# A change to a kernel

A Trainium2 kernel in raw Bass. Each change is traced through the code before it is run; then its result is given, and at the end why.

## The inputs

From the reference program:

~~~python
D_MODEL = 1024
BATCH = 1
SEQ = 1024
DEPTH = 1
CHUNK = 64
PLE_DIM = 256
NORM_EPS = 1e-6
NEG_INF = -1e30
GLA_HEADS = 4
GLA_DK = 128
GLA_DV = 256
GLA_GATE_RANK = 16
GLA_GATE_TEMP = 16.0
SWA_Q_HEADS = 16
SWA_KV_HEADS = 4
SWA_GROUP = SWA_Q_HEADS // SWA_KV_HEADS
SWA_HEAD_DIM = 64
SWA_WINDOW = 128
SWA_WINDOW_CHUNKS = SWA_WINDOW // CHUNK
PEER_HEADS = 8
PEER_NKEYS = 128
PEER_EXPERTS = PEER_NKEYS * PEER_NKEYS
PEER_QDIM = 256
PEER_HALF = PEER_QDIM // 2
PEER_TOPK = 16
PEER_TOKEN_BLOCK = 128
IN_SIZES = (GLA_HEADS * GLA_DK, GLA_HEADS * GLA_DK, GLA_HEADS * GLA_DV, GLA_HEADS * GLA_DV, GLA_GATE_RANK,
            SWA_Q_HEADS * SWA_HEAD_DIM, SWA_KV_HEADS * SWA_HEAD_DIM, SWA_KV_HEADS * SWA_HEAD_DIM)
IN_OFFSETS = tuple(sum(IN_SIZES[:i + 1]) for i in range(len(IN_SIZES) - 1))
IN_WIDTH = sum(IN_SIZES)
kernel_name = 'hybrid_gla_swa_peer_block'
_drawn_inputs = setup_inputs
def setup_inputs(seed: int = 0) -> dict:
    key = jax.random.key(seed)
    ks = jax.random.split(key, 24)
    f32 = jnp.float32
    L = DEPTH
    D = D_MODEL
    def nrm(k, shape, scale):
        return jax.random.normal(k, shape, f32) * scale
    def gain(k, shape):
        return 1.0 + 0.02 * jax.random.normal(k, shape, f32)
    return {
        'x': nrm(ks[0], (BATCH, SEQ, D), 1.0),
        'p': nrm(ks[1], (DEPTH, BATCH, SEQ, PLE_DIM), 1.0),
        'norm_mix': gain(ks[2], (L, D)),
        'w_in': nrm(ks[3], (L, D, IN_WIDTH), D ** -0.5),
        'w_gla_a2': nrm(ks[4], (L, GLA_GATE_RANK, GLA_HEADS * GLA_DK), GLA_GATE_RANK ** -0.5),
        'b_gla_a': 1.0 + nrm(ks[5], (L, GLA_HEADS * GLA_DK), 0.1),
        'gla_onorm': gain(ks[6], (L, GLA_DV)),
        'swa_sinks': nrm(ks[7], (L, SWA_Q_HEADS), 0.5),
        'w_gla_out': nrm(ks[8], (L, GLA_HEADS * GLA_DV, D), (GLA_HEADS * GLA_DV) ** -0.5),
        'w_swa_out': nrm(ks[9], (L, SWA_Q_HEADS * SWA_HEAD_DIM, D), (SWA_Q_HEADS * SWA_HEAD_DIM) ** -0.5),
        'w_branch_gate': nrm(ks[10], (L, D, 2 * D), D ** -0.5),
        'b_branch_gate': nrm(ks[11], (L, 2 * D), 0.02),
        'w_out': nrm(ks[12], (L, D, D), D ** -0.5),
        'norm_ffn': gain(ks[13], (L, D)),
        'peer_wq': nrm(ks[14], (L, D, PEER_HEADS * PEER_QDIM), D ** -0.5),
        'peer_subkeys': nrm(ks[15], (L, 2, PEER_NKEYS, PEER_HALF), PEER_HALF ** -0.5),
        'peer_u': nrm(ks[16], (L, PEER_EXPERTS, D), D ** -0.5),
        'peer_v': nrm(ks[17], (L, PEER_EXPERTS, D), 0.2),
        'norm_ple': gain(ks[18], (L, D)),
        'w_ple_gate': nrm(ks[19], (L, D, D), D ** -0.5),
        'w_ple_proj': nrm(ks[20], (L, PLE_DIM, D), PLE_DIM ** -0.5),
        'norm_final': gain(ks[21], (D,)),
    }
def setup_inputs(seed=0):
    import zlib
    import numpy as np
    out = dict(_drawn_inputs(seed))
    spreads = {}
    factors = {'norm_mix': 3.431,
     'b_gla_a': 2.963,
     'gla_onorm': 16.121,
     'swa_sinks': 64.0,
     'b_branch_gate': 8.0,
     'norm_ffn': 34.016,
     'norm_ple': 64.0,
     'norm_final': 7.544}
    for name, (base, spread) in spreads.items():
        noise = np.random.default_rng([zlib.crc32(name.encode()), seed]).standard_normal(out[name].shape)
        drawn = base * np.exp(spread * noise) if base else spread * noise
        out[name] = __import__('jax').numpy.asarray(drawn.astype(out[name].dtype))
    for name, factor in factors.items():
        out[name] = (out[name] * factor).astype(out[name].dtype)
    return out
~~~

## The kernel

This version passes the check below. Parts that the changes do not touch are left out, as marked.

~~~python
from contextlib import ExitStack
import numpy as np
import concourse.bass as bass
from concourse import mybir
ALU = mybir.AluOpType
ACT = mybir.ActivationFunctionType
AX = mybir.AxisListType
F32 = mybir.dt.float32
U32 = mybir.dt.uint32
P = 128
D = 1024
KT = D // P
SEQ = 1024
NTILE = SEQ // P
CHUNK = 64
EPS = 1e-6
GH, GDK, GDV, GRANK, GTEMP = 4, 128, 256, 16, 16.0
QH, KVH, HD = 16, 4, 64
GROUP = QH // KVH
BAND = 3 * CHUNK
FAR = 1e33
NH, NK, TOPK = 8, 128, 16
NHEAD = NTILE * NH
LOW = -3.0e38
SEGS = (1, 2, 2, 2, 1)
NSEG = len(SEGS)
TT = max(SEGS)
SEG = TT * P
AT = [sum(SEGS[:s]) for s in range(NSEG)]
PW = 256
RS = 3
DS = 3
TK = 11
NS = 10
HB = 2
STEPS = TOPK // 2
ROWS = NHEAD * TOPK
END = NHEAD * STEPS
PER_TILE = NH * STEPS
AHEAD = 2 * STEPS
ODD = tuple(range(1, TOPK, 2))
ON_PE = [(), ODD, ODD, ODD, ODD, ODD, ODD, ODD]
SPARE = 6
IS_PE = [at % TOPK in ON_PE[at // (NH * TOPK)] and at % (NH * TOPK) >= SPARE for at in range(ROWS)]
PE_UPTO, DVE_UPTO = [0], [0]
for _at in range(ROWS):
    PE_UPTO.append(PE_UPTO[-1] + IS_PE[_at])
    DVE_UPTO.append(DVE_UPTO[-1] + (not IS_PE[_at]))
GROUPS = ((0, 1), (2, 3), (4, 5), (6,), (7,))
HOST = {0: 2, 1: 3, 2: 4}
GUEST = {h: q for q, h in HOST.items()}
TAIL = ["T0", "T1", "pg0", "pg1", "pg2", "pg3", "pp", "T2"]
TILES_BY = [sum(len(g) for g in GROUPS[:q]) for q in range(len(GROUPS) + 1)]
def tiles_in(s, n):
    return len(GROUPS[s]) if n in TAIL else SEGS[s]
def front_names(s):
    tt = SEGS[s]
    names = ["nx", "hT0", "hT1", "ga", "gk0", "gk1", "la", "gv0", "gv1", "gv2", "gv3", "gq0", "gq1", "u0",
             "gr0", "gr1", "gr2", "gr3", "o0", "sk", "sv", "t0"]
    names += {1: ["sq0", "sq1", "lg0", "sq2", "ex0", "sq3", "va0", "bgg0", "lg1", "bgg1", "ex1", "glo0", "va1", "bgg2",
                  "glo1", "bgg3", "glo2", "bgs0", "glo3"],
              2: ["sq0", "o1", "sq1", "sq2", "t1", "sq3", "lg0", "bgg0", "ex0", "bgg1", "va0", "glo0", "lg1", "bgg2",
                  "ex1", "glo1", "va1", "bgg3", "lg2", "glo2", "ex2", "bgs0", "va2", "lg3", "glo3", "ex3", "bgs1",
                  "va3"],
              3: ["sq0", "o1", "sq1", "t1", "o2", "sq2", "t2", "lg0", "sq3", "ex0", "bgg0", "va0", "lg1", "bgg1",
                  "ex1", "glo0", "va1", "lg2", "bgg2", "ex2", "glo1", "va2", "lg3", "bgg3", "ex3", "glo2", "va3",
                  "lg4", "bgs0", "ex4", "va4", "lg5", "glo3", "ex5", "bgs1", "va5"]}[tt]
    names += (["bgs1"] if tt == 1 else []) + ["swo0", "bgs2", "swo1", "bgs3", "swo2", "swo3",
                                                     "wo0", "wo1", "wo2", "wo3", "rt", "hb0", "hb1", "wq0", "wq1"]
    if s in GUEST:
        names += ["T0", "wq2", "T1", "wq3", "pg0", "wq4", "pg1", "wq5", "pg2", "wq6", "pg3", "wq7", "pp", "wq8", "T2"]
    else:
        names += [f"wq{j}" for j in range(2, NH + 1)]
    return names
PIECES = ([f"{w}{c}" for w, n in (("gk", 2), ("gv", 4), ("gq", 2), ("gr", 4)) for c in range(n)] + ["sk", "sv"]
          + [f"{w}{c}" for w, n in (("sq", 4), ("bgg", 4), ("glo", 4), ("bgs", 4), ("swo", 4), ("wo", 4), ("wq", NH),
                                    ("pg", 4)) for c in range(n)] + ["pp"])
BEHIND = {"hT0": "nx", "la": "ga", "u0": "la", "o0": "u0", "t0": "o0", "o1": "t0", "t1": "o1", "o2": "t1", "t2": "o2",
          "T1": "T0", "T2": "pp", "wo0": "swo3", "rt": "wo3", "hb0": "rt", "bgg2": "glo0", "bgg3": "glo1",
          "bgs0": "glo2", "bgs1": "glo3", "bgs2": "swo0", "bgs3": "swo1", "swo2": "swo0", "swo3": "swo1",
          "glo2": "glo0", "glo3": "glo1"}
BEHIND.update({f"ex{b}": f"lg{b}" for b in range(2 * TT)})
BEHIND.update({f"va{b}": f"ex{b}" for b in range(2 * TT)})
BEHIND.update({f"lg{b + 1}": f"va{b}" for b in range(2 * TT - 1)})
def plan():
    found = []
    for s in range(NSEG):
        names = [(GUEST[s] if n in TAIL else s, n) for n in front_names(s)]
        last = [n for _, n in names].index("wq1")
        due = PER_TILE * AT[s] - AHEAD - 2
        begin = found[-1][0] + 1 if found else due - last
        at = {}
        for i, (of, n) in enumerate(names):
            step = begin + i * (due - begin) // last if i <= last else due + i - last
            step = max([step, *list(at.values())[-1:], at.get(BEHIND.get(n), step - 1) + 1])
            at[n] = step
            found.append((step, of, n))
    for q, tiles in enumerate(GROUPS):
        if q not in HOST:
            begin = max(found[-1][0] + 1, PER_TILE * (tiles[-1] + 1) + 4)
            found += [(begin + i, q, n) for i, n in enumerate(TAIL)]
    return found
PLAN = plan()
FIRST, LAST = PLAN[0][0], PLAN[-1][0] + 1
STEP_OF = {(s, n): at for at, s, n in PLAN}
AT_STEP = {}
for _at, _s, _n in PLAN:
    AT_STEP.setdefault(_at, []).append((_s, _n))
def feature_banks(tt):
    return [(0, 1)] if 2 * tt * P <= 512 else [(0,), (1,)]
def token_banks(tt):
    return [tuple(range(t, min(t + 2, tt))) for t in range(0, tt, 2)]
def bank_uses(s, n):
    tt = tiles_in(s, n)
# ... lines 115 to 136 left out
def has_vector_part(s, n):
    if n[:2] == "wq":
        return n != "wq0"
    return n in ("nx", "ga", "la", "u0", "o0", "o1", "o2", "T0", "pp", "T2", "wo3", "rt") or (
        n in ("t0", "t1") and int(n[1]) + 1 < SEGS[s]) or n[:2] in ("lg", "ex") or n[:3] in ("glo", "swo")
# ... lines 142 to 146 left out
LOADS = [((s, n), n, USES_END[s, n] - (len(token_banks(SEGS[s])) if n[:2] == "wq" and n != "wq0" else 0))
         for _, s, n in PLAN if n in PIECES]
BATCHES = [sum(2 * t for t in SEGS[:s]) for s in range(NSEG + 1)]
def seg_of(i):
    return max(s for s in range(NSEG) if AT[s] <= i)
class Count:
    def __init__(self):
        self.n = 0
    def next(self):
        self.n += 1
        return self.n
def build(nc, a, out):
    with ExitStack() as ctx:
        def sb(name, shape, dt=F32):
            return ctx.enter_context(nc.sbuf_tensor(name, shape, dt))
        def ps(name, shape):
            return ctx.enter_context(nc.psum_tensor(name, shape, F32))
        def sem(name):
            return ctx.enter_context(nc.semaphore(name))
        def dram(name, shape):
            return nc.dram_tensor(name, shape, F32, kind="Internal").ap()
# ... lines 168 to 191 left out
        def by_feature_tile(b):
            return b[:].rearrange("p (f n) -> p f n", f=KT)
        def by_token_tile(b):
            return b[:].rearrange("p (t n) -> p t n", t=TT)
        hT = by_feature_tile(bufA)
        x1 = by_token_tile(bufA)
        x2 = by_token_tile(bufA)
        gr = by_token_tile(bufB)
        yglT = bufB[:].rearrange("p (t f n) -> p f t n", t=TT, f=KT)
        h2 = by_token_tile(bufB)
# ... lines 202 to 209 left out
        tp = by_token_tile(bufQ)
        HALF = 512 * TT
# ... lines 212 to 226 left out
        junk = bufX[:, 2048:3072]
# ... lines 228 to 233 left out
        stat_h = sb("stat_h", [P, 3, TT])
        stat_t = sb("stat_t", [P, 3, 2 * TT])
# ... lines 236 to 253 left out
        gexp = sb("gexp", [P, 4, TOPK])
        gsum = sb("gsum", [P, 4, 1])
        ginv = sb("ginv", [P, 2, 1])
        dots = sb("dots", [P, 3, TOPK])
# ... lines 258 to 285 left out
        share_step = sem("share_step")
# ... lines 287 to 291 left out
        gelu_done = sem("gelu_done")
        wts_done = sem("wts_done")
# ... lines 294 to 306 left out
        CONST_READY = 16 * len(consts)
        SETUP = 5
# ... lines 309 to 312 left out
        def vector_done(eng, now, s, n):
            assert STEP_OF[s, n] < STEP_OF[now], (now, s, n)
            eng.wait_ge(vec_done, VEC_ORDER[s, n])
        def last_batch(s):
            return 2 * SEGS[s] - 1
        block = ctx.enter_context(nc.Block())
        @block.sync
        def _(sp):
            def tiles(t, s):
                return t[AT[s]:AT[s] + SEGS[s]].rearrange("t p d -> p t d")
            def x_rows(s):
                return x_t[:, AT[s]:AT[s] + SEGS[s], :]
            loaded = Count()
            def weights_for(n):
                while loaded.n < len(LOADS) and STEP_OF[LOADS[loaded.n][0]] <= n:
                    m = loaded.next() - 1
                    _, name, _ = LOADS[m]
                    if m >= RS:
                        sp.wait_ge(bank_full, LOADS[m - RS][2])
                    sp.dma_start(slab[:, m % RS, :], a["slabs"][PIECES.index(name)]).then_inc(slab_in[m % RS], 16)
            def after_stage(at, s, n):
                if at == 1 and n == "bgs3":
                    sp.wait_ge(bank_full, USES_END[s, "bgs3"])
                    sp.dma_start(x1[:, 0:SEGS[s], :], x_rows(s)).then_inc(xres_in, 16)
                if at == 2 and n == "swo3":
                    sp.wait_ge(vec_done, VEC_ORDER[s, "swo3"])
                    sp.dma_start(g_ffn, a["g_ffn"].partition_broadcast(P)).then_inc(gffn_in, 16)
                if at == 2 and n == "wo3":
                    sp.wait_ge(vec_done, VEC_ORDER[s, "wo3"])
                    sp.dma_start(tiles(x1_d, s), x1[:, 0:SEGS[s], :]).then_inc(x1_out, 16)
                if at == 2 and n == "rt":
                    sp.wait_ge(vec_done, VEC_ORDER[s, "rt"])
                    sp.dma_start(tiles(h_d, s), h2[:, 0:SEGS[s], :]).then_inc(h_out, 16)
                if at == 1 and n == f"wq{NH}" and s + 1 < NSEG:
                    sp.wait_ge(bank_full, USES_END[s, n])
                    sp.dma_start(xs[:, 0:SEGS[s + 1], :], x_rows(s + 1)).then_inc(x_in, 16)
                if at == 0 and n == "T0":
# ... lines 350 to 356 left out
                    for t in tiles_of:
                        sp.wait_ge(x2_out[t % 2], 16 * (t // 2 + 1))
                    sp.dma_start(x2[:, 0:tt, :], x2_d[t0:t0 + tt].rearrange("t p d -> p t d")).then_inc(x2_in, 16)
                    if s in HOST:
                        sp.wait_ge(bank_full, USES_END[HOST[s], f"va{last_batch(HOST[s])}"])
                    sp.dma_start(tpT[:, :, 0:tt * P], a["pT"][:, :, t0 * P:(t0 + tt) * P]).then_inc(tp_in, 16)
                    sp.dma_start(g_fin, a["g_fin"].partition_broadcast(P)).then_inc(gfin_in, 16)
                if at == 2 and n == "T2":
                    sp.wait_ge(vec_done, VEC_ORDER[s, "T2"])
                    t0, tt = GROUPS[s][0], len(GROUPS[s])
                    sp.dma_start(out_t[:, t0:t0 + tt, :], x2[:, 0:tt, :]).then_inc(tail_out, 16)
            sp.dma_start(xs[:, 0:SEGS[0], :], x_rows(0)).then_inc(x_in, 16)
            for dst, src in consts:
                sp.dma_start(dst, src).then_inc(const_in, 16)
            for n in range(FIRST, LAST + 3):
                i, at = divmod(n + 10, PER_TILE)
                if at == 0 and 0 <= i < NTILE:
                    sp.wait_ge(x1_out, 16 * (seg_of(i) + 1))
                    if i >= 2:
                        sp.wait_ge(x2_out[i % 2], 16 * (i // 2))
                    sp.dma_start(acc[:, i % 2, :], x1_d[i]).then_inc(acc_in[i % 2], 16)
                i, at = divmod(n + (10 if HB > 1 else 0), PER_TILE)
                if at == 0 and 0 <= i < NTILE:
                    sp.wait_ge(h_out, 16 * (seg_of(i) + 1))
                    if i >= HB:
                        sp.wait_ge(dot_done, (i - HB + 1) * NH * TOPK)
                    sp.dma_start(hbuf[:, i % HB, :], h_d[i]).then_inc(h_in[i % HB], 16)
                i, at = divmod(n - 3, PER_TILE)
                if at == 0 and 1 <= i <= NTILE:
                    sp.wait_ge(x2_done, i)
                    sp.dma_start(x2_d[i - 1], acc[:, (i - 1) % 2, :]).then_inc(x2_out[(i - 1) % 2], 16)
# ... lines 388 to 409 left out
        def _(pe):
# ... lines 411 to 413 left out
            def bank_for():
                n = used.next() - 1
                if n >= 2:
                    pe.wait_ge(emptied, n - 1)
                return bank[:, n % 2, :]
            def emptied_through(s, n):
                pe.wait_ge(emptied, USES_END[s, n])
            def next_piece():
                n = pieces.next() - 1
                pe.wait_ge(slab_in[n % RS], 16 * (n // RS + 1))
                return slab[:, n % RS, :].rearrange("p (k n) -> p k n", k=KT)
            def turned(src, f0, tt):
                for f in range(f0, f0 + 4, 2):
                    for gs in feature_banks(tt):
                        b = bank_for()
                        for g in gs:
                            for t in range(tt):
                                c0 = ((g - gs[0]) * tt + t) * P
                                m = nc.tensor.transpose(b[:, c0:c0 + P], src[:, t, (f + g) * P:(f + g) * P + P],
                                                        ident[:])
                        m.then_inc(bank_full, 1)
            def by_feature(src, tt):
                w = next_piece()
                for gs in feature_banks(tt):
                    b = bank_for()
                    for g in gs:
                        o = b[:, (g - gs[0]) * tt * P:(g - gs[0] + 1) * tt * P]
                        for k in range(KT):
                            m = mm(o, w[:, k, g * P:g * P + P], src(k), start=(k == 0), stop=(k == KT - 1))
                    m.then_inc(bank_full, 1)
            def by_token(src, tt):
                w = next_piece()
                for ts in token_banks(tt):
                    b = bank_for()
                    for t in ts:
                        c0 = (t - ts[0]) * PW
                        for k in range(KT):
                            m = mm(b[:, c0:c0 + PW], src[:, k, t * P:t * P + P], w[:, k, :],
                                   start=(k == 0), stop=(k == KT - 1))
                    m.then_inc(bank_full, 1)
            def features(src, tt):
                return lambda k: src[:, k, 0:tt * P]
            def u_of(t):
                for half in range(2):
                    r0 = half * CHUNK
                    for h in range(GH):
                        m = mm(uw[half][:, h, :], kdec[r0:r0 + CHUNK, t, h * GDK:h * GDK + GDK],
                               gv[r0:r0 + CHUNK, t, h * GDV:h * GDV + GDV], start=True, stop=True)
                    m.then_inc(u_full, 1)
            def o_of(t):
                for half in range(2):
                    r0 = half * CHUNK
                    c0 = t * P + r0
                    for h in range(GH):
                        m = mm(ow[r0:r0 + CHUNK, h, :], gqT[:, h, c0:c0 + CHUNK], state[:, half, h, :],
                               start=True, stop=True)
                m.then_inc(o_full, 1)
            def turn_o():
                for odd in range(2):
                    b = bank_for()
                    for j in range(4):
                        f = 2 * j + odd
                        m = nc.tensor.transpose(b[:, j * P:j * P + P], otok[:, f * P:f * P + P], ident[:])
                    m.then_inc(bank_full, 1)
            def logits(batch):
                t = batch // 2
                for e in range(2):
                    g = 2 * (batch % 2) + e
                    r0 = (g % 2) * HD
                    for j in range(GROUP):
                        o = wide[:, 2 * e + j // 2, (j % 2) * BAND:(j % 2) * BAND + BAND]
                        m = mm(o, sqT[r0:r0 + HD, (g // 2) * GROUP + j, t * P:t * P + P],
                               skT[r0:r0 + HD, g // 2, t * P:t * P + BAND], start=True, stop=True)
                m.then_inc(logit_full, 1)
            def values(batch):
                t = batch // 2
                for e in range(2):
                    g = 2 * (batch % 2) + e
                    r0 = (g % 2) * HD
                    for half in range(2):
                        b = bank_for()
                        for j in range(2):
                            for blk in range(2):
                                c0 = (2 * j + blk) * P
                                m = nc.tensor.transpose(b[:, c0:c0 + P], probs[:, GROUP * e + 2 * half + j,
                                                                              blk * P:blk * P + P], ident[:])
                        m.then_inc(bank_full, 1)
                    pe.wait_ge(emptied, used.n)
                    b = bank_for()
                    for blk in range(2):
                        m = mm(b[r0:r0 + HD, :], sv[:, t + blk, g * HD:g * HD + HD], pT[:, :, blk, :],
                               start=(blk == 0), stop=(blk == 1))
                    m.then_inc(bank_full, 1)
            def stage(s, n):
# ... lines 508 to 510 left out
                if kind == "hT":
                    if c == 0:
                        pe.wait_ge(scaled, AT[s] + tt)
                    turned(xs, 4 * c, tt)
                elif n == "ga":
# ... lines 516 to 611 left out
            def add_row(at):
                i = at // (NH * TOPK)
                m = PE_UPTO[at]
                first, last = PE_UPTO[i * NH * TOPK], PE_UPTO[(i + 1) * NH * TOPK] - 1
                if m == first and i:
                    pe.wait_ge(x2_done, i)
                pe.wait_ge(diag_done, m + 1)
                pe.wait_ge(uv_in[at % NS], (at // NS + 1) * 16)
                for c in range(2):
                    ins = mm(ysum[:, c, :], diag[:, m % DS, :], uv[:, at % NS, D + c * 512:D + c * 512 + 512],
                             start=(m == first), stop=(m == last))
                ins.then_inc(v_used_pe, 1)
            rows_due = []
            def add_rows():
                while rows_due:
                    add_row(rows_due.pop(0))
# ... lines 628 to 636 left out
        def _(act):
# ... lines 638 to 641 left out
            def full():
                n = used.next()
                act.wait_ge(bank_full, n)
                return bank[:, (n - 1) % 2, :]
            def copied(dst, src, **kw):
                fn(dst, src, kw.pop("func", ACT.Copy), **kw).then_inc(emptied, 1)
            def square_sums(out, pieces):
                for src, dst in pieces:
                    if squares.n:
                        act.wait_ge(squared, squares.n)
                    squares.next()
                    fn(out[:, 0:src.shape[-1]], src, ACT.Square, accum_out=dst).then_inc(squared, 1)
                act.wait_ge(squared, squares.n)
            def root(dst, src, width):
                fn(dst, src, ACT.Sqrt, bias=eps[:], scale=1.0 / width).then_inc(root_done, 1)
            def pair(dst, f, tt, **kw):
                for gs in feature_banks(tt):
                    copied(dst[:, f + gs[0]:f + gs[-1] + 1, 0:tt * P],
                           full()[:, 0:len(gs) * tt * P].rearrange("p (f n) -> p f n", f=len(gs)), **kw)
            def rows(dst, c, tt, **kw):
                for ts in token_banks(tt):
                    copied(dst[:, ts[0]:ts[-1] + 1, c * PW:c * PW + PW],
                           full()[:, 0:len(ts) * PW].rearrange("p (t n) -> p t n", t=len(ts)), **kw)
            def scaled_pair(dst, f, tt, gain):
                for gs in feature_banks(tt):
                    b = full()
                    for g in gs:
                        m = fn(dst[:, f + g, 0:tt * P], b[:, (g - gs[0]) * tt * P:(g - gs[0] + 1) * tt * P], ACT.Copy,
                               scale=gain[:, f + g:f + g + 1])
                    m.then_inc(emptied, 1)
            def sigmoids(slot, f, b0, tt):
                for gs in feature_banks(tt):
                    b = full()
                    for g in gs:
                        m = fn(gates[:, slot, g, 0:tt * P], b[:, (g - gs[0]) * tt * P:(g - gs[0] + 1) * tt * P],
                               ACT.Sigmoid, bias=b_bg[:, b0 + f + g:b0 + f + g + 1])
                    m.then_inc(emptied, 1)
            def window_exps():
                for j in range(2 * GROUP):
                    fn(probs[:, j, CHUNK:256], probs[:, j, CHUNK:256], ACT.Exp, bias=sm[:, 1, j:j + 1],
                       accum_out=sm[:, 3, j:j + 1]).then_inc(window_exp, 1)
                fn(sm[:, 4, :], sm[:, 2, :], ACT.Exp).then_inc(window_exp, 1)
            def window_out(batch):
                t = batch // 2
                for e in range(2):
                    g = 2 * (batch % 2) + e
                    r0 = (g % 2) * HD
                    for half in range(2):
                        copied(pT[:, 2 * half:2 * half + 2, :, :].rearrange("p j b n -> p (j b) n"),
                               full().rearrange("p (j n) -> p j n", n=P))
                    copied(yswT[r0:r0 + HD, (g // 2) * GROUP:(g // 2) * GROUP + GROUP, t * P:t * P + P],
                           full()[r0:r0 + HD, :].rearrange("p (j n) -> p j n", j=GROUP))
            def turn_o(t):
                for odd in range(2):
                    copied(yglT[:, odd:8:2, t, :], full().rearrange("p (f n) -> p f n", f=4),
                           scale=g_on[:, odd:odd + 1])
            def ring_free(now, s, i):
                if i >= 2:
                    vector_done(act, now, s, f"glo{i - 2}" if i < 6 else f"swo{i - 6}")
            def stage(s, n):
                tt, now = tiles_in(s, n), (s, n)
                kind, c = (n[:-1], int(n[-1])) if n[-1].isdigit() else (n, 0)
                if n == "nx":
                    act.wait_ge(x_in, 16 * (s + 1))
                    square_sums(junk, [(xs[:, t, :], stat_x[:, 0, t:t + 1]) for t in range(tt)])
                    root(stat_x[:, 1, 0:tt], stat_x[:, 0, 0:tt], D)
                elif kind == "hT":
                    if c == 0:
                        vector_done(act, now, s, "nx")
                        for t in range(tt):
                            fn(xs[:, t, :], xs[:, t, :], ACT.Copy, scale=stat_x[:, 2, t:t + 1]).then_inc(scaled, 1)
                        if s:
                            act.wait_ge(x1_out, 16 * s)
                        if s - 1 in GUEST:
                            act.wait_ge(tail_out, 16 * (GUEST[s - 1] + 1))
                    for f in range(4 * c, 4 * c + 4, 2):
                        scaled_pair(hT, f, tt, g_mix)
                elif n == "ga":
# ... lines 720 to 722 left out
                    for t in range(tt):
                        b = full()
                        fn(zs[:, t, :], b, ACT.Copy)
                        copied(loga[:, t, :], b, func=ACT.Abs)
                    act.wait_ge(emptied, used.n)
                    gate_ops.next()
                    fn(loga[:, 0:tt, :], loga[:, 0:tt, :], ACT.Exp, scale=-1.0).then_inc(gate_step, 1)
                    act.wait_ge(gate_step, gate_ops.n)
                    gate_ops.next()
                    fn(loga[:, 0:tt, :], loga[:, 0:tt, :], ACT.Ln, bias=1.0).then_inc(gate_step, 1)
                elif kind == "gk":
                    rows(kdec, c, tt)
# ... lines 735 to 743 left out
                elif kind == "gr":
                    if c == 0 and s:
                        act.wait_ge(h_out, 16 * s)
                    rows(gr, c, tt, func=ACT.Silu)
                elif kind == "o":
                    if c:
                        vector_done(act, now, s, f"o{c - 1}")
                    act.wait_ge(o_full, AT[s] + c + 1)
                    square_sums(junk_o, [(ow[:, h, :], gstat[:, 0, h:h + 1]) for h in range(GH)])
                    root(gstat[:, 1, :], gstat[:, 0, :], GDV)
# ... lines 754 to 776 left out
                    ring_free(now, s, 4 + c)
                    pair(branch[:, c % 2], 0, tt)
                elif kind == "wo":
                    rows(h2, c, tt)
                elif n == "rt":
                    vector_done(act, now, s, "wo3")
                    root(stat_h[:, 1, 0:tt], stat_h[:, 0, 0:tt], D)
                elif kind == "hb":
                    for f in range(4 * c, 4 * c + 4, 2):
                        pair(h2T, f, tt)
                elif kind == "wq":
                    if c < NH:
                        pair(pq[:, c % 2], 0, tt)
                    if c:
                        if c >= 3:
                            vector_done(act, now, s, f"wq{c - 2}")
                        rows(ysc[:, (c - 1) % 2], 0, tt)
                elif n == "T0":
                    act.wait_ge(x2_in, 16 * (s + 1))
                    square_sums(junk, [(x2[:, t, :], stat_t[:, 0, t:t + 1]) for t in range(tt)])
                    root(stat_t[:, 1, 0:tt], stat_t[:, 0, 0:tt], D)
                elif n == "T1":
                    vector_done(act, now, s, "T0")
                    if s in HOST:
                        act.wait_ge(h_out, 16 * (HOST[s] + 1))
                    elif s:
                        vector_done(act, now, s - 1, "T2")
                    for t in range(tt):
                        fn(tn[:, t, :], x2[:, t, :], ACT.Copy, scale=stat_t[:, 2, t:t + 1]).then_inc(tail_scaled, 1)
                    for f in range(0, KT, 2):
                        scaled_pair(thT, f, tt, g_ple)
                elif kind == "pg":
                    rows(tn, c, tt, func=ACT.Sigmoid)
                elif n == "pp":
                    for q in range(2):
                        for t in range(tt):
                            copied(tp[:, t, 512 * q:512 * q + 512], full())
                elif n == "T2":
                    vector_done(act, now, s, "pp")
                    root(stat_t[:, 1, TT:TT + tt], stat_t[:, 0, TT:TT + tt], D)
            def peer_exp(m):
                act.wait_ge(topk_step, TK * m + 6)
                if m >= 4:
                    act.wait_ge(wts_done, STEPS * (m - 3))
                fn(gexp[:, m % 4, :], tv[:], ACT.Exp, bias=negmax[:], accum_out=gsum[:, m % 4, :]).then_inc(topk_exp, 1)
            def gelu(n):
                g, at = divmod(n, STEPS)
                part = dots[:, g % 3, 2 * at:2 * at + 2]
                act.wait_ge(dot_done, 2 * n + 2)
                fn(part, part, ACT.Gelu_apprx_tanh).then_inc(gelu_done, 1)
            def diagonal(at):
                g, k = divmod(at, TOPK)
                m = PE_UPTO[at]
                act.wait_ge(wts_done, at // 2 + 1)
                if m >= DS:
                    act.wait_ge(v_used_pe, m - DS + 1)
                fn(diag[:, m % DS, :], ident[:], ACT.Copy, scale=dots[:, g % 3, k:k + 1]).then_inc(diag_done, 1)
            act.wait_ge(const_in, CONST_READY)
            act.wait_ge(setup, SETUP)
            for n in range(FIRST, LAST + 1):
                for at in (2 * (n - 2), 2 * (n - 2) + 1):
                    if 0 <= at < ROWS and IS_PE[at]:
                        diagonal(at)
                if 0 <= n - 1 < END:
                    gelu(n - 1)
                g, at = divmod(n, STEPS)
                if at == 4 and 0 <= g + 2 < NHEAD:
                    peer_exp(g + 2)
                for s, name in AT_STEP.get(n - 1, []):
                    stage(s, name)
                    assert used.n == USES_END[s, name], (s, name)
        @block.vector
        def _(dve):
            v = nc.vector
# ... lines 851 to 853 left out
            def step(ins):
                steps.next()
                ins.then_inc(vec_step, 1)
            def settle():
                if steps.n:
                    dve.wait_ge(vec_step, steps.n)
            def inverse(dst, src):
                dve.wait_ge(root_done, roots.next())
                step(v.reciprocal(dst, src))
            def states(s, t):
                for half in range(2):
                    settle()
                    dve.wait_ge(u_full, 2 * (AT[s] + t) + half + 1)
                    for h in range(GH):
                        step(v.scalar_tensor_tensor(
                            out=state[:, half, h, :], in0=state[:, 1 - half, h, :],
                            scalar=dec[:, h, 2 * t + half:2 * t + half + 1], in1=uw[half][:, h, :],
                            op0=ALU.mult, op1=ALU.add))
            def gated_o(t):
                inverse(gstat[:, 2, :], gstat[:, 1, :])
                settle()
                for h in range(GH):
                    step(v.scalar_tensor_tensor(
                        out=otok[:, h * GDV:h * GDV + GDV], in0=ow[:, h, :], scalar=gstat[:, 2, h:h + 1],
                        in1=gr[:, t, h * GDV:h * GDV + GDV], op0=ALU.mult, op1=ALU.mult))
# ... lines 879 to 899 left out
            def normed_probs(s, batch):
                dve.wait_ge(window_exp, WEXP * (BATCHES[s] + batch + 1))
                step(v.tensor_tensor(sm[:, 3, :], sm[:, 3, :], sm[:, 4, :], ALU.add))
                settle()
                step(v.reciprocal(sm[:, 4, :], sm[:, 3, :]))
                settle()
                step(v.tensor_tensor(probs[:, :, CHUNK:256], probs[:, :, CHUNK:256],
                                     sm[:, 4, :].unsqueeze(2).broadcast_to([P, 2 * GROUP, BAND]), ALU.mult))
# ... lines 908 to 924 left out
            def stage(s, n):
# ... lines 926 to 951 left out
                elif kind == "swo":
                    part = (slice(None), slice(0, 2), slice(0, tt * P))
                    mp = mT[:, 2 * c:2 * c + 2, 0:tt * P]
                    step(v.tensor_tensor(branch[:, c % 2][part], branch[:, c % 2][part], gates[:, c % 2][part],
                                         ALU.mult))
                    if c == 0 and s + 1 < NSEG:
                        step(v.tensor_copy(skT[:, :, 0:CHUNK], skT[:, :, tt * P:tt * P + CHUNK]))
                        step(v.tensor_copy(sv[:, 0, :], sv[:, tt, :]))
                    settle()
                    step(v.tensor_tensor(mp, mp, branch[:, c % 2][part], ALU.add))
                elif n == "wo3":
                    dve.wait_ge(xres_in, 16 * (s + 1))
                    step(v.tensor_tensor(x1[:, 0:tt, :], x1[:, 0:tt, :], h2[:, 0:tt, :], ALU.add))
                    settle()
                    for t in range(tt):
                        step(v.scalar_tensor_tensor(out=h2[:, t, :], in0=x1[:, t, :], scalar=1.0, in1=x1[:, t, :],
                                                    op0=ALU.mult, op1=ALU.mult, accum_out=stat_h[:, 0, t:t + 1]))
                elif n == "rt":
                    inverse(stat_h[:, 2, 0:tt], stat_h[:, 1, 0:tt])
                    settle()
                    dve.wait_ge(gffn_in, 16 * (s + 1))
                    for t in range(tt):
                        step(v.scalar_tensor_tensor(out=h2[:, t, :], in0=x1[:, t, :], scalar=stat_h[:, 2, t:t + 1],
                                                    in1=g_ffn, op0=ALU.mult, op1=ALU.mult))
                elif kind == "wq":
                    largest(s, c - 1)
                elif n == "T0":
                    inverse(stat_t[:, 2, 0:tt], stat_t[:, 1, 0:tt])
                elif n == "pp":
                    step(v.tensor_tensor(tp[:, 0:tt, :], tp[:, 0:tt, :], tn[:, 0:tt, :], ALU.mult))
                    settle()
                    step(v.tensor_tensor(x2[:, 0:tt, :], x2[:, 0:tt, :], tp[:, 0:tt, :], ALU.add))
                    settle()
                    for t in range(tt):
                        step(v.scalar_tensor_tensor(out=tp[:, t, :], in0=x2[:, t, :], scalar=1.0, in1=x2[:, t, :],
                                                    op0=ALU.mult, op1=ALU.mult,
                                                    accum_out=stat_t[:, 0, TT + t:TT + t + 1]))
                elif n == "T2":
                    inverse(stat_t[:, 2, TT:TT + tt], stat_t[:, 1, TT:TT + tt])
                    settle()
                    dve.wait_ge(gfin_in, 16 * (s + 1))
                    for t in range(tt):
                        step(v.scalar_tensor_tensor(out=x2[:, t, :], in0=x2[:, t, :],
                                                    scalar=stat_t[:, 2, TT + t:TT + t + 1],
                                                    in1=g_fin, op0=ALU.mult, op1=ALU.mult))
                settle()
                dve.sem_inc(vec_done, 1)
            def topk(m, j):
                base = TK * m
                i, h = divmod(m, NH)
                slot = i - AT[seg_of(i)]
                val = vals[:, slot, h]
                if base + j:
                    dve.wait_ge(topk_step, base + j)
                if j == 0:
                    ins = v.tensor_tensor(cand.rearrange("p (i j) -> p i j", i=TOPK),
                                          val[:, 0, :].unsqueeze(2).broadcast_to([P, TOPK, TOPK]),
                                          val[:, 1, :].unsqueeze(1).broadcast_to([P, TOPK, TOPK]), ALU.add)
                elif j == 1:
                    if m:
                        dve.wait_ge(topk_exp, m)
                    ins = v.max(tv[:, 0:8], cand)
                elif j == 2:
                    ins = v.max_index(pos[:, 0:8], tv[:, 0:8], cand)
                elif j == 3:
                    ins = v.match_replace(cand, tv[:, 0:8], cand, LOW)
                elif j == 4:
                    ins = v.max(tv[:, 8:16], cand)
                elif j == 5:
                    v.max_index(pos[:, 8:16], tv[:, 8:16], cand)
                    ins = v.tensor_scalar(negmax[:], tv[:, 0:1], -1.0, None, ALU.mult)
                elif j == 6:
                    v.tensor_scalar(posi[:, 0], pos[:], 4, None, ALU.logical_shift_right)
                    v.tensor_scalar(posi[:, 1], pos[:], 15, None, ALU.bitwise_and)
                    ins = v.tensor_copy(lidf[:], lidx[:, slot, h])
                elif j == 7:
                    ins = v.tensor_copy(posf[:], posi[:])
                elif j == 8:
                    ins = v.tensor_tensor(hot[:], iota16[:].unsqueeze(1).unsqueeze(1).broadcast_to([P, 2, TOPK, TOPK]),
                                          posf[:].unsqueeze(3).broadcast_to([P, 2, TOPK, TOPK]), ALU.is_equal)
                elif j == 9:
                    ins = v.tensor_tensor(hot[:], hot[:], lidf[:].unsqueeze(2).broadcast_to([P, 2, TOPK, TOPK]), ALU.mult)
                else:
                    ins = v.tensor_reduce(picked[:].rearrange("p q k -> p (q k)"),
                                          hot[:].rearrange("p q k i -> p (q k) i"), AX.X, ALU.add)
                ins.then_inc(topk_step, 1)
            def numbers(m):
                dve.wait_ge(topk_step, TK * (m + 1))
                if m >= 4:
                    dve.wait_ge(v_used_pe, PE_UPTO[(m - 3) * TOPK])
                    dve.wait_ge(v_used_dve, DVE_UPTO[(m - 3) * TOPK])
                v.scalar_tensor_tensor(out=idx[:, m % 4, :], in0=picked[:, 0, :], scalar=float(NK),
                                       in1=picked[:, 1, :], op0=ALU.mult, op1=ALU.add).then_inc(idx_ready, 1)
            def topk_at(n, at):
                m, within = divmod(2 * n + at, TOPK)
                if 0 <= m + 2 < NHEAD:
                    if within < TK:
                        topk(m + 2, within)
                    elif within == TK:
                        numbers(m + 2)
            def dot(at):
                g, k = divmod(at, TOPK)
                i = g // NH
                if at % (NH * TOPK) == 0:
                    dve.wait_ge(h_in[i % HB], 16 * (i // HB + 1))
                if g >= 3 and k == 0:
                    dve.wait_ge(diag_done, PE_UPTO[(g - 2) * TOPK])
                dve.wait_ge(uv_in[at % NS], (at // NS + 1) * 16)
                row = uv[:, at % NS, 0:D]
                v.scalar_tensor_tensor(out=row, in0=row, scalar=1.0, in1=hbuf[:, i % HB, :], op0=ALU.mult, op1=ALU.mult,
                                       accum_out=dots[:, g % 3, k:k + 1]).then_inc(dot_done, 1)
            def shares(m, j):
                if j == 0:
                    dve.wait_ge(topk_exp, m + 1)
                    v.reciprocal(ginv[:, m % 2, :], gsum[:, m % 4, :]).then_inc(share_step, 1)
                else:
                    dve.wait_ge(share_step, 2 * m + 1)
                    v.tensor_scalar(gexp[:, m % 4, :], gexp[:, m % 4, :], ginv[:, m % 2, :], None, ALU.mult
                                    ).then_inc(share_step, 1)
            def weights(n):
                g, at = divmod(n, STEPS)
                part = slice(2 * at, 2 * at + 2)
                dve.wait_ge(gelu_done, n + 1)
                dve.wait_ge(share_step, 2 * g + 2)
                v.tensor_tensor(dots[:, g % 3, part], dots[:, g % 3, part], gexp[:, g % 4, part], ALU.mult
                                ).then_inc(wts_done, 1)
            def add_row(at):
                g, k = divmod(at, TOPK)
                i = g // NH
                m = DVE_UPTO[at]
                dve.wait_ge(wts_done, at // 2 + 1)
                if m:
                    dve.wait_ge(v_used_dve, m)
                if m == DVE_UPTO[i * NH * TOPK]:
                    dve.wait_ge(acc_in[i % 2], 16 * (i // 2 + 1))
                row = acc[:, i % 2, :]
                v.scalar_tensor_tensor(out=row, in0=uv[:, at % NS, D:2 * D], scalar=dots[:, g % 3, k:k + 1], in1=row,
                                       op0=ALU.mult, op1=ALU.add).then_inc(v_used_dve, 1)
            def second_residual(i):
                last = (i + 1) * NH * TOPK
                dve.wait_ge(v_used_dve, DVE_UPTO[last])
                if PE_UPTO[last] == PE_UPTO[last - NH * TOPK]:
                    dve.sem_inc(x2_done, 1)
                else:
                    dve.wait_ge(v_used_pe, PE_UPTO[last])
                    halves = acc[:, i % 2, :].rearrange("p (c n) -> p c n", c=2)
                    v.tensor_tensor(halves, halves, ysum[:], ALU.add).then_inc(x2_done, 1)
# ... lines 1099 to 1103 left out
            dve.wait_ge(setup, SETUP)
            dve.wait_ge(const_in, CONST_READY)
            for n in range(FIRST, LAST + 1):
                for at in range(2):
                    if 0 <= n < END:
                        dot(2 * n + at)
                    if at == 0 and 0 <= n - 1 < END:
                        weights(n - 1)
                    topk_at(n, at)
                for at in (2 * (n - 1), 2 * (n - 1) + 1):
                    if 0 <= at < ROWS and not IS_PE[at]:
                        add_row(at)
                for s, name in AT_STEP.get(n - 1, []):
                    if has_vector_part(s, name):
                        stage(s, name)
                g, at = divmod(n, STEPS)
                if at >= 6 and 0 <= g + 2 < NHEAD:
                    shares(g + 2, at - 6)
                i, at = divmod(n - 2, PER_TILE)
                if at == 0 and 1 <= i <= NTILE:
                    second_residual(i - 1)
WEXP = 2 * GROUP + 1
def shape_tables():
    q = np.arange(P)[:, None]
    k = np.arange(P)[None, :]
    tri = ((q // CHUNK == k // CHUNK) & (q > k)).astype(np.float32)
    chunk_of = (q // CHUNK == np.arange(2)[None, :]).astype(np.float32)
    col = np.arange(BAND)[None, :]
    near = (col // CHUNK == q // CHUNK) | (col // CHUNK == q // CHUNK + 1)
    far = np.abs(q - (col - CHUNK)).astype(np.float32)
    later = np.where(near, far, FAR).astype(np.float32)
    first = np.where(near & (col >= CHUNK), far, FAR).astype(np.float32)
    return {"ident": np.eye(P, dtype=np.float32), "tri": tri, "chunk_of": chunk_of,
            "dist": np.stack([first, later], 1), "iota16": np.arange(TOPK, dtype=np.float32)}
def kernel(**inputs):
# ... lines 1139 to 1141 left out
    def feature_major(g, n):
        return np.ascontiguousarray(g.reshape(n, P).T)
    def by_rows(w):
        return w.reshape(-1, P, w.shape[1]).transpose(1, 0, 2).reshape(P, -1)
    w = a["w_in"][0]
    at = np.cumsum([0, 512, 512, 1024, 1024, GRANK, 1024, 256, 256])
# ... lines 1148 to 1174 left out
    aps = {k: nc.dram_tensor(f"in_{k}", v.shape, F32, kind="ExternalInput").ap() for k, v in arrays.items()}
    out = nc.dram_tensor("out_0", (SEQ, D), F32, kind="ExternalOutput").ap()
# ... lines 1177 to 1180 left out
~~~

## The check

Each version is built for the chip and then run in the instruction-level simulator with its race detector on. The run must end, and the outputs must be finite and agree with the reference within bounds. A version can fail by a data race, a semaphore race, a deadlock, NaN or inf, wrong values, a read of memory that it has not written, or a refusal by the build. The simulator fills memory that was never written with NaN and refuses most reads of bytes that still belong to an earlier tile.

## Change 1, to the kernel above

~~~diff
--- before.py
+++ after.py
@@ -37,9 +37,11 @@
 ROWS = NHEAD * TOPK
 END = NHEAD * STEPS
 PER_TILE = NH * STEPS
-AHEAD = 2 * STEPS
+AHEAD = 12
+AT_ONCE = -5
 ODD = tuple(range(1, TOPK, 2))
-ON_PE = [(), ODD, ODD, ODD, ODD, ODD, ODD, ODD]
+MOST = tuple(k for k in range(TOPK) if k % 4)
+ON_PE = [(1, 4, 7, 10, 13), ODD, ODD, ODD, ODD, MOST, MOST, MOST]
 SPARE = 6
 IS_PE = [at % TOPK in ON_PE[at // (NH * TOPK)] and at % (NH * TOPK) >= SPARE for at in range(ROWS)]
 PE_UPTO, DVE_UPTO = [0], [0]
@@ -87,17 +89,18 @@
     for s in range(NSEG):
         names = [(GUEST[s] if n in TAIL else s, n) for n in front_names(s)]
         last = [n for _, n in names].index("wq1")
-        due = PER_TILE * AT[s] - AHEAD - 2
+        due = PER_TILE * AT[s] - AHEAD - 2 if s else AT_ONCE - 2
+        gap = 2 if s in GUEST else 1
         begin = found[-1][0] + 1 if found else due - last
         at = {}
         for i, (of, n) in enumerate(names):
-            step = begin + i * (due - begin) // last if i <= last else due + i - last
+            step = begin + i * (due - begin) // last if i <= last else due + gap * (i - last)
             step = max([step, *list(at.values())[-1:], at.get(BEHIND.get(n), step - 1) + 1])
             at[n] = step
             found.append((step, of, n))
     for q, tiles in enumerate(GROUPS):
         if q not in HOST:
-            begin = max(found[-1][0] + 1, PER_TILE * (tiles[-1] + 1) + 4)
+            begin = max(found[-1][0] + 3, PER_TILE * (tiles[-1] + 1) + 4)
             found += [(begin + i, q, n) for i, n in enumerate(TAIL)]
     return found
 PLAN = plan()
@@ -369,13 +372,13 @@
             for dst, src in consts:
                 sp.dma_start(dst, src).then_inc(const_in, 16)
             for n in range(FIRST, LAST + 3):
-                i, at = divmod(n + 10, PER_TILE)
+                i, at = divmod(n + 5, PER_TILE)
                 if at == 0 and 0 <= i < NTILE:
                     sp.wait_ge(x1_out, 16 * (seg_of(i) + 1))
                     if i >= 2:
                         sp.wait_ge(x2_out[i % 2], 16 * (i // 2))
                     sp.dma_start(acc[:, i % 2, :], x1_d[i]).then_inc(acc_in[i % 2], 16)
-                i, at = divmod(n + (10 if HB > 1 else 0), PER_TILE)
+                i, at = divmod(n + (5 if HB > 1 else 0), PER_TILE)
                 if at == 0 and 0 <= i < NTILE:
                     sp.wait_ge(h_out, 16 * (seg_of(i) + 1))
                     if i >= HB:
@@ -780,6 +783,7 @@
                     rows(h2, c, tt)
                 elif n == "rt":
                     vector_done(act, now, s, "wo3")
+                    square_sums(junk, [(x1[:, t, :], stat_h[:, 0, t:t + 1]) for t in range(tt)])
                     root(stat_h[:, 1, 0:tt], stat_h[:, 0, 0:tt], D)
                 elif kind == "hb":
                     for f in range(4 * c, 4 * c + 4, 2):
@@ -813,17 +817,24 @@
                             copied(tp[:, t, 512 * q:512 * q + 512], full())
                 elif n == "T2":
                     vector_done(act, now, s, "pp")
+                    square_sums(junk, [(x2[:, t, :], stat_t[:, 0, TT + t:TT + t + 1]) for t in range(tt)])
                     root(stat_t[:, 1, TT:TT + tt], stat_t[:, 0, TT:TT + tt], D)
             def peer_exp(m):
                 act.wait_ge(topk_step, TK * m + 6)
                 if m >= 4:
                     act.wait_ge(wts_done, STEPS * (m - 3))
                 fn(gexp[:, m % 4, :], tv[:], ACT.Exp, bias=negmax[:], accum_out=gsum[:, m % 4, :]).then_inc(topk_exp, 1)
-            def gelu(n):
+            def weights(n):
                 g, at = divmod(n, STEPS)
                 part = dots[:, g % 3, 2 * at:2 * at + 2]
                 act.wait_ge(dot_done, 2 * n + 2)
                 fn(part, part, ACT.Gelu_apprx_tanh).then_inc(gelu_done, 1)
+                if n % STEPS == 0:
+                    act.wait_ge(share_step, 2 * g + 2)
+                act.wait_ge(gelu_done, n + 1)
+                for k in (2 * at, 2 * at + 1):
+                    m = fn(dots[:, g % 3, k:k + 1], dots[:, g % 3, k:k + 1], ACT.Copy, scale=gexp[:, g % 4, k:k + 1])
+                m.then_inc(wts_done, 1)
             def diagonal(at):
                 g, k = divmod(at, TOPK)
                 m = PE_UPTO[at]
@@ -838,10 +849,12 @@
                     if 0 <= at < ROWS and IS_PE[at]:
                         diagonal(at)
                 if 0 <= n - 1 < END:
-                    gelu(n - 1)
-                g, at = divmod(n, STEPS)
-                if at == 4 and 0 <= g + 2 < NHEAD:
-                    peer_exp(g + 2)
+                    weights(n - 1)
+                m, at = divmod(n + AHEAD - 4, STEPS)
+                if at == 0 and 1 <= m < NHEAD:
+                    peer_exp(m)
+                if n == AT_ONCE + 1:
+                    peer_exp(0)
                 for s, name in AT_STEP.get(n - 1, []):
                     stage(s, name)
                     assert used.n == USES_END[s, name], (s, name)
@@ -962,10 +975,6 @@
                 elif n == "wo3":
                     dve.wait_ge(xres_in, 16 * (s + 1))
                     step(v.tensor_tensor(x1[:, 0:tt, :], x1[:, 0:tt, :], h2[:, 0:tt, :], ALU.add))
-                    settle()
-                    for t in range(tt):
-                        step(v.scalar_tensor_tensor(out=h2[:, t, :], in0=x1[:, t, :], scalar=1.0, in1=x1[:, t, :],
-                                                    op0=ALU.mult, op1=ALU.mult, accum_out=stat_h[:, 0, t:t + 1]))
                 elif n == "rt":
                     inverse(stat_h[:, 2, 0:tt], stat_h[:, 1, 0:tt])
                     settle()
@@ -981,11 +990,6 @@
                     step(v.tensor_tensor(tp[:, 0:tt, :], tp[:, 0:tt, :], tn[:, 0:tt, :], ALU.mult))
                     settle()
                     step(v.tensor_tensor(x2[:, 0:tt, :], x2[:, 0:tt, :], tp[:, 0:tt, :], ALU.add))
-                    settle()
-                    for t in range(tt):
-                        step(v.scalar_tensor_tensor(out=tp[:, t, :], in0=x2[:, t, :], scalar=1.0, in1=x2[:, t, :],
-                                                    op0=ALU.mult, op1=ALU.mult,
-                                                    accum_out=stat_t[:, 0, TT + t:TT + t + 1]))
                 elif n == "T2":
                     inverse(stat_t[:, 2, TT:TT + tt], stat_t[:, 1, TT:TT + tt])
                     settle()
@@ -1043,12 +1047,16 @@
                 v.scalar_tensor_tensor(out=idx[:, m % 4, :], in0=picked[:, 0, :], scalar=float(NK),
                                        in1=picked[:, 1, :], op0=ALU.mult, op1=ALU.add).then_inc(idx_ready, 1)
             def topk_at(n, at):
-                m, within = divmod(2 * n + at, TOPK)
-                if 0 <= m + 2 < NHEAD:
+                m, within = divmod(2 * (n + AHEAD) + at, TOPK)
+                if 1 <= m < NHEAD:
                     if within < TK:
-                        topk(m + 2, within)
+                        topk(m, within)
                     elif within == TK:
-                        numbers(m + 2)
+                        numbers(m)
+                if (n, at) == (AT_ONCE, 0):
+                    for piece in range(TK):
+                        topk(0, piece)
+                    numbers(0)
             def dot(at):
                 g, k = divmod(at, TOPK)
                 i = g // NH
@@ -1068,13 +1076,6 @@
                     dve.wait_ge(share_step, 2 * m + 1)
                     v.tensor_scalar(gexp[:, m % 4, :], gexp[:, m % 4, :], ginv[:, m % 2, :], None, ALU.mult
                                     ).then_inc(share_step, 1)
-            def weights(n):
-                g, at = divmod(n, STEPS)
-                part = slice(2 * at, 2 * at + 2)
-                dve.wait_ge(gelu_done, n + 1)
-                dve.wait_ge(share_step, 2 * g + 2)
-                v.tensor_tensor(dots[:, g % 3, part], dots[:, g % 3, part], gexp[:, g % 4, part], ALU.mult
-                                ).then_inc(wts_done, 1)
             def add_row(at):
                 g, k = divmod(at, TOPK)
                 i = g // NH
@@ -1107,8 +1108,6 @@
                 for at in range(2):
                     if 0 <= n < END:
                         dot(2 * n + at)
-                    if at == 0 and 0 <= n - 1 < END:
-                        weights(n - 1)
                     topk_at(n, at)
                 for at in (2 * (n - 1), 2 * (n - 1) + 1):
                     if 0 <= at < ROWS and not IS_PE[at]:
@@ -1116,9 +1115,11 @@
                 for s, name in AT_STEP.get(n - 1, []):
                     if has_vector_part(s, name):
                         stage(s, name)
-                g, at = divmod(n, STEPS)
-                if at >= 6 and 0 <= g + 2 < NHEAD:
-                    shares(g + 2, at - 6)
+                m, at = divmod(n + AHEAD, STEPS)
+                if at >= 6 and 1 <= m < NHEAD:
+                    shares(m, at - 6)
+                if n in (AT_ONCE + 2, AT_ONCE + 3):
+                    shares(0, n - AT_ONCE - 2)
                 i, at = divmod(n - 2, PER_TILE)
                 if at == 0 and 1 <= i <= NTILE:
                     second_residual(i - 1)
~~~

### Trace

1. The diff, hunk by hunk.
 - Constants: `AHEAD` 16 to 12, new `AT_ONCE = -5`, and `ON_PE` gives tile 0 some PE rows and tiles 5 to 7 twelve rows in sixteen. This touches `IS_PE`, `diag`, `ysum`, `v_used_pe`, `v_used_dve`.
 - `plan()`: segment 0 is due at -7, guest segments use gap 2, and the late tails begin 3 steps later.
 - SP: `acc` and `hbuf` loads at `n + 5`.
 - ACT `rt` and `T2`: `square_sums` into `junk`, replacing DVE sums into `h2` and `tp`.
 - ACT `weights`: Gelu plus two Copies with `scale=gexp`; the DVE `weights` is removed.
 - `peer_exp`, `topk_at`, `shares`: shifted, with group 0 done in one burst.

2. Does the new plan keep its dependencies? For segment 0, `begin = due - last`, so stages take one step each: `wo3` -12, `rt` -11, `wq1` -7, `wq8` 0. Segment 1 then begins at 1, is due at 50, and `last` is 64. Step i is `1 + i*49//64`, raised by `BEHIND`: `swo0` 39, `swo1` 40, `swo2` 42, `swo3` 43, `wo0` 44, `wo3` 46, `rt` 47, `hb0` 48, `wq0` 49, `wq1` 50, `wq8` 57. The chain `lg0` (22) to `va3` (38) needs 11 steps and has 16. The due step holds.

3. Guest segments. Segment 2 is due at 178: `T0` 180, `wq2` 182, `wq8` 206, `T2` 208. Segment 3 is due at 306 and ends at 336. Segment 4 is due at 434 and `T2` is at 464. Tail 3 begins at max(467, 452) = 467, after the store that SP issues for step 464 at `at == 2`, n = 466. Tail 4 begins at max(477, 516) = 516; tile 7 finishes at DVE n = 514. Hosted tiles end at 130, 258 and 386, before 180, 308 and 436.

4. Are the scores ready for `topk`? `topk(m,0)` for m >= 1 runs at n = 8m - 12. Group 0 runs at -5, after `wq1` ran on DVE at n = -6 and settled. Group 1 runs at -4; `wq2` at step -6 ran at n = -5. Tile 1 starts at m = 8, n = 52, with `wq1` run at 51. For segment 2, head h starts at 180 + 8h, and `wq{h+1}` runs at 179 + 4h. Overwriting is also ordered: the old segment's last head reads `lidx` at 64*AT - 17, and the new `wq1` writes at 64*AT - 13. All on DVE, where the stage's closing `settle()` and the later pieces' `topk_step` waits order them.

5. Counts of the burst. `topk(0,0)` has base + j = 0 and no wait; pieces 1 to 10 wait 1 to 10; `numbers(0)` waits 11. Group 1 waits from 11. At n = -5 the general branch gives m = 0 (14 and 15 over 16), so it emits nothing twice. `peer_exp(0)` is at ACT n = -4 and waits 6; `topk(1,1)` at DVE n = -4 waits `topk_exp` 1. ACT reaches it after stages of step -6, which need only earlier DVE stages. `peer_exp(1)` is at n = 0, after piece 5 at n = -2. No cycle.

6. Shares. `shares(0)` at -3 and -2, `shares(1)` at 2 and 3, generally 8m - 6 and 8m - 5, after `peer_exp(m)` at 8m - 8. `share_step` rises in order of m. `weights(8m)` at ACT n = 8m + 1 waits `2*g + 2`, already issued.

7. The moved `weights`. Gelu writes two columns; `act.wait_ge(gelu_done, n + 1)` precedes the Copies that read them. The scale operand is a `[P,1]` SBUF pointer, which ACTIVATE takes according to the Trainium skill's page "ScalarE: Activation LUTs". The increment sits on the second Copy; the PSUM page says the ScalarE queue is strict FIFO, and both Copies are on that queue. Testing `share_step` only for `n % STEPS == 0` suffices, since the semaphore only rises and the other seven calls follow on ACT.

8. Can `dot` overwrite `dots[:, g % 3]` under an ACT Copy? Row k = 15 of group g - 3 is either a PE row, whose `diag_done` is waited for and whose diagonal waited for all eight `wts_done`, or a DVE row, where DVE itself waited for `wts_done, at // 2 + 1`. Either way closed. `gexp` slot reuse: `peer_exp(m)` waits `STEPS * (m - 3)`; at n = 8m - 8 ACT has already issued 8m - 8 increments, so the self-wait is met.

9. Does DVE now wait on ACT in a ring? DVE `add_row` at n needs `weights(n - 1)` of ACT iteration n. That needs `dot_done` 2n, issued at DVE n - 1, and ACT's stages through step n - 2, whose `vector_done` waits are strictly earlier steps. At a tile end, `second_residual` at 64i + 2 follows that iteration's dots, so ACT can reach 64i + 3 first. No cycle in the printed waits.

10. Twelve PE rows in sixteen with `DS = 3`: diagonal m waits for row m - 3 to be used. For k = 7 the preceding rows are 6, 5, 3; the slot owner is 3, two pairs back rather than three with `ODD`. So ACT at n + 1 needs PE to have used pair n - 3. When PE empties `rows_due` is left out; this margin cannot be checked on the page.

11. Tile 0 on PE: rows 7, 10, 13 first, m = 0 starts `ysum` with `start`, and `second_residual(0)` now takes the branch waiting `v_used_pe` before it adds. Row 0 stays on DVE, so `acc_in` is still awaited. Tile 1's first PE row waits `x2_done` 1. The sums before and after are accounted for.

12. SP loads: tile 0 at n = -5, with `h_out` issued at -9; tile 1 at 59, with segment 1 stored at 48 and 49. The reuse wait for tile 2 at 123 needs `x2_out` of tile 0, issued at 67, and `dot_done` 128.

13. Moved square sums. In `rt`, ACT waits `vec_done` of `wo3`, whose `settle()` covers the write of `x1`. `square_sums` waits `squared` before `root`, and DVE's `inverse` waits `root_done` before rewriting `h2`. The SP store of `x1` only reads. `T2` waits `pp` likewise, and DVE scales `x2` only after the root.

14. Is `junk` (`bufX[:, 2048:3072]`) free then? At `T0` it is already written while `g_fin` is being loaded, so `g_fin` lies elsewhere. At `rt`, PE has finished reading for `wo3`, since `h2` was summed. `g_ffn`, loaded after `swo3` and read in `rt`, is a view whose definition is left out; an overlap would clobber it. Nothing printed places it there.

15. Weighing: all traced counts, orders and slots close. The riskiest new access is the in-place Copy on `dots`, closed by `act.wait_ge(gelu_done, n + 1)` and, toward the next writer, `dve.wait_ge(diag_done, PE_UPTO[(g - 2) * TOPK])` together with the DVE rows' own `wts_done` wait. Two unseen places remain, the layout of `g_ffn` and the PE row timing; neither shows a fault. The forecast is a pass.

Verdict before the run: it passes the check (chance of passing: 71 in 100).

### Result

The version passed the check. It also gave the right result on a Trainium2 chip.

## Why change 1 passed

A near version deadlocked:

~~~text
DeadlockException: Deadlock detected!
simulate(): machine quiescent with 6 timeline(s) still parked — deadlock:
  Core 0: SP waits for an instruction of its own.
  Core 0: SP is stuck at I-688 (EventSemaphore, just before kernel.py:362): tail_out (Sem153) is 32 and must be >= 48. SP I-695 (DMACopy, kernel.py:370) would add 16, but comes 5 instructions after this wait, on the same engine; 2 more instructions would add to it.
  Core 0: DVE is stuck at I-26279 (Reciprocal, kernel.py:875): root_done (Sem112) is 24 and must be >= 25. ACT I-18450 (Activation, kernel.py:659) would add 1, but comes 3 instructions after I-18447, where ACT is stuck; 3 more instructions would add to it.
[cut]
~~~

From that version to this one:

~~~diff
--- before.py
+++ after.py
@@ -101,5 +101,5 @@
     for q, tiles in enumerate(GROUPS):
         if q not in HOST:
-            begin = max(found[-1][0] + 1, PER_TILE * (tiles[-1] + 1) + 4)
+            begin = max(found[-1][0] + 3, PER_TILE * (tiles[-1] + 1) + 4)
             found += [(begin + i, q, n) for i, n in enumerate(TAIL)]
     return found
~~~

A place easily broken is where the first late tail follows the last hosted one. `gap = 2` and the new `AHEAD` put segment 4's due step at 434 and the hosted tail's `T2` at 464; SP stores that tail at `at == 2`, which the trace takes as step 466; the loop that calls `after_stage` is left out. `begin = max(found[-1][0] + 3, PER_TILE * (tiles[-1] + 1) + 4)` gives tail 3's `T0` step 467.

The near version has `+ 1`, hence 465. SP then meets `T0`'s loads before it issues the store for 464. Its message says so: SP waits for `tail_out` 48, holds 32, and the `DMACopy` that would add 16 "comes 5 instructions after this wait, on the same engine". SP thus blocks its own store. The wait line is left out; the load after it is likely `x2_d` into `x2`. ACT likely waits for that load in `T0`, so `root_done` stays at 24 and DVE's `Reciprocal` parks at 25.

Before the change the floor protected it: `T2` fell at 430 + 15 = 445, stored at 447, and `PER_TILE * (tiles[-1] + 1) + 4` is 452. The rule, from message and code: a queue may not wait for an increment it issues later.

The trace in hindsight. The forecast was right. Step 3 decided it: 467 comes "after the store that SP issues for step 464 at `at == 2`, n = 466". It rests on left-out lines for the call order of `after_stage`, and the `tail_out` wait itself went unnamed.

Step 1 is false: "the late tails begin 3 steps later". The offset rises from 1 to 3, which moves tail 3 by two steps (465 to 467), and tail 4 not at all, since 516 governs it.

The other counts recompute. Step 15 ranks the `dots` Copy as riskiest; the near run shows a fault at the tail order instead. Its "Two unseen places remain" is also false: the lines that call `after_stage`, on which step 3 rests, are unseen too. Steps 10 and 14 rested on unseen lines; the pass settles the PE row timing as no deadlock and the `g_ffn` layout as no clobber by `junk` for the simulator, and the chip run gave the right result.

To carry over. When a change stretches a schedule whose stages issue their stores some steps late on the queue that also waits for them, recompute the next stage's start against that late store, since a floor that used to decide the start may no longer do so.
